# A change to a kernel

A Trainium2 kernel in Tile for eight cores. Each change is traced through the code before it is run; then its result is given, and at the end why.

## The inputs

From the reference program:

~~~python
D_MODEL = 2048
BATCH = 1
SEQ = 256
DEPTH = 2
HEAD_DIM = 128
N_A = DEPTH // 2
N_B = DEPTH - N_A
N_HEADS_A = 12
N_KV_A = 2
HPG_A = N_HEADS_A // N_KV_A
CMP_LEN = 32
CMP_STRIDE = 16
CMP_HIDDEN = 256
SLC_BLK = 64
N_SEL = 16
WIN_A = 512
Q_BLK_A = 64
DIL_CONFIGS = ((128, 1), (512, 4), (2048, 16))
N_DIL_GROUPS = len(DIL_CONFIGS)
DIL_HEADS = 4
N_KV_B = DIL_HEADS
Q_BLK_B = 128
N_MEM = 256
N_MEM_HEADS = 4
D_FF = -(-(8 * D_MODEL) // (3 * 256)) * 256
ROPE_THETA = 10000.0
EPS = 1e-6
NEG_INF = -1e30
TINY = 1e-30
A_Q = N_HEADS_A * HEAD_DIM
A_KV = 6 * N_KV_A * HEAD_DIM
A_GATE = 3 * N_HEADS_A
MEM_Q = N_MEM_HEADS * HEAD_DIM
A_IN = A_Q + A_KV + A_GATE + MEM_Q
A_OUT_IN = A_Q + MEM_Q
B_Q = N_DIL_GROUPS * DIL_HEADS * HEAD_DIM
B_IN = B_Q + MEM_Q
B_OUT_IN = DIL_HEADS * HEAD_DIM + MEM_Q
kernel_name = "yoco_nsa_dilated_mem_swiglu"
~~~

The reference program's inputs, by name, type and shape, before any split over the cores:

~~~text
x: bfloat16 [1, 256, 2048]
mem: bfloat16 [1, 256, 2048]
a_norm_attn: bfloat16 [1, 2048]
a_w_in: bfloat16 [1, 2048, 3620]
a_gate_bias: bfloat16 [1, 36]
a_cmp_pe_k: bfloat16 [1, 32, 128]
a_cmp_w1_k: bfloat16 [1, 4096, 256]
a_cmp_w2_k: bfloat16 [1, 256, 128]
a_cmp_pe_v: bfloat16 [1, 32, 128]
a_cmp_w1_v: bfloat16 [1, 4096, 256]
a_cmp_w2_v: bfloat16 [1, 256, 128]
a_norm_mem: bfloat16 [1, 2048]
a_w_mem_kv: bfloat16 [1, 2048, 1024]
a_w_out: bfloat16 [1, 2048, 2048]
a_norm_ffn: bfloat16 [1, 2048]
a_w_gate: bfloat16 [1, 2048, 5632]
a_w_up: bfloat16 [1, 2048, 5632]
a_w_down: bfloat16 [1, 5632, 2048]
kv_norm: bfloat16 [2048]
w_kv_shared: bfloat16 [2048, 1024]
b_norm_attn: bfloat16 [1, 2048]
b_w_in: bfloat16 [1, 2048, 2048]
b_norm_mem: bfloat16 [1, 2048]
b_w_mem_kv: bfloat16 [1, 2048, 1024]
b_w_out: bfloat16 [1, 1024, 2048]
b_norm_ffn: bfloat16 [1, 2048]
b_w_gate: bfloat16 [1, 2048, 5632]
b_w_up: bfloat16 [1, 2048, 5632]
b_w_down: bfloat16 [1, 5632, 2048]
final_norm: bfloat16 [2048]
~~~

## The kernel

This version passes the check below. Parts that the changes do not touch are left out, as marked.

~~~python
import numpy as np
import ml_dtypes
import concourse.bass as bass
from concourse import mybir
S8 = ("core_a", "core_b", "hbm")
BF = mybir.dt.bfloat16
H = mybir.dt.float16
HS = 1.0 / 16
F32 = mybir.dt.float32
ACT = mybir.ActivationFunctionType
OP = mybir.AluOpType
X = mybir.AxisListType.X
G8 = [list(range(8))]
D = 2048
KT = 16
T = 128
FF = 704
# ... lines 18 to 45 left out
def _consts():
# ... lines 47 to 51 left out
    for c in range(8):
        for h in range(2):
# ... lines 54 to 64 left out
            for g, (w, r) in enumerate(((128, 1), (512, 4), (2048, 16))):
# ... lines 66 to 71 left out
    for c in range(8):
        f = [c < 6, c not in (2, 3), c < 4]
        for i, v in enumerate(f):
# ... lines 75 to 82 left out
def kernel(tc, ins, outs):
    nc = tc.nc
    out = outs[0]
    V, A, P, PE = nc.vector, nc.scalar, nc.gpsimd, nc.tensor
# ... lines 87 to 94 left out
    with tc.sbuf_pool(name="sb", bufs=1) as sb, tc.sbuf_pool(name="wk", bufs=2) as wk, \
            tc.psum_pool(name="ps", bufs=1) as ps, tc.manual_schedule():
# ... lines 97 to 103 left out
        def ldw(o, i):
            depth = depths[0]
            d = nc.sync.dma_start(out=o, in_=i)
            if len(chain) >= depth:
                tc.add_manual_dep(d.ins, chain[-depth].ins.name, SY, reason="paced load")
            chain.append(d)
            return d
        def bank(name, dt=F32):
            return ps.tile([128, 512 if dt == F32 else 1024], dt, name=name, tag="b", bufs=8)
        early2 = sb.tile([128, 2 * KT * FF], BF, name="early2", tag="wgu")
        xin = [early2[:, D * h:D * h + D] for h in range(2)]
        ident = sb.tile([128, 128], BF, name="ident")
        gsrc0 = sb.tile([16, 128], BF, name="gsrc0")
        gsrc = sb.tile([86, 128], BF, name="gsrc")
# ... lines 118 to 126 left out
        lds(ident[:], id_d[:, :])
# ... lines 128 to 130 left out
        wkt = sb.tile([128, KT, 128], BF, name="wkt")
        ok_ = sp * 128 + ((sp + 2) // 8) * 256 + 1536
        ld(wkt[:], win[:, :, bass.ds(ok_, 128)])
        wv = sb.tile([128, KT, 64], BF, name="wv")
        ov = sp * 64 + (sp // 4) * 256 + 2304
        ld(wv[:], win[:, :, bass.ds(ov, 64)])
        pes = sb.tile([8, 128], BF, name="pes")
# ... lines 138 to 141 left out
        wq = sb.tile([128, KT, 256], BF, name="wq")
# ... lines 143 to 147 left out
        memin = [early[:, 8192 + 2048 * h:10240 + 2048 * h].bitcast(BF) for h in range(2)]
        for h in range(2):
            ldw(memin[h], ins["mem"][0, 128 * h:128 * h + 128, :])
        for i in range(3, 5):
            ld_gain(i)
        xo = wk.tile([128, 2, 256], BF, name="xo", tag="qc")
        w1 = sb.tile([128, 2, 4, 256], BF, name="w1")
        w2 = sb.tile([128, 2, 2, 128], BF, name="w2")
        for i, n in enumerate("kv"):
            ldw(w1[:, i], ins[f"a_cmp_w1_{n}"][0].rearrange("(l p) c -> p l c", p=128))
        wg = sb.tile([128, KT, 36], BF, name="wg")
        ldw(wg[:], win[:, :, 3072:3108])
        ld(xo[:], ins["x"][0, :, bass.ds(sp * 256, 256)].rearrange("(t p) c -> p t c", p=128))
        ld_gain(5)
        wmem = [sb.tile([128, KT, 128], BF, name="wmema", tag="wmem"), sb.tile([128, KT, 128], BF, name="wmemb", tag="wkt")]
        def load_wmem(l):
            src = ins["ab"[l] + "_w_mem_kv"][0].rearrange("(k p) c -> p k c", p=128)
            for k in range(0, KT, 4):
                ldw(wmem[l][:, k:k + 4], src[:, k:k + 4])
                if l == 0 and k == 4:
                    ld_gain(6)
                    ld_gain(7)
        def load_wout(l):
            kt = 16 if l == "a" else 8
            t = sb.tile([128, kt, 256], BF, name=f"wout{l}", tag="wq")
            src = ins[f"{l}_w_out"][0].rearrange("(k p) c -> p k c", p=128)
# ... lines 174 to 188 stand in the diff
            for k in range(5):
                for j in range(2):
                    ldw(wdt[:, k, 1024 * j:1024 * j + 1024], ds_[128 * k:128 * k + 128, 1024 * j:1024 * j + 1024])
            ldw(wdt[0:64, 5, :], ds_[640:704, :])
            return wdt
        load_wmem(0)
        gb = sb.tile([1, 36], BF, name="gb")
        ld(gb[:], ins["a_gate_bias"][:, :])
        hm = sb.tile([96, 6], F32, name="hm")
        ld(hm[:], hm_d[:, :])
        masks = sb.tile([128, MEND], BF, name="masks")
# ... lines 200 to 209 stand in the diff
        V.tensor_copy(identh[:], ident[:])
        ones_r = sb.tile([1, 128], BF, name="ones_r")
        V.memset(ones_r[:], 1.0)
        ones_c = sb.tile([128, 1], BF, name="ones_c")
        V.memset(ones_c[:], 1.0)
        mhalf = sb.tile([128, 1], F32, name="mhalf")
        V.memset(mhalf[:], -0.5)
        onesf = sb.tile([128, 128], F32, name="onesf")
        V.memset(onesf[:], 1.0)
        exp6 = sb.tile([32, 2, 96], F32, name="exp6")
        for h in range(2):
            V.tensor_copy(exp6[:, h].rearrange("p (a b) -> p a b", a=6), ident[0:32, 16 * h:16 * h + 16].unsqueeze(1).to_broadcast([32, 6, 16]))
        ones8 = onesf[0:8, :]
        def warm(n):
            p = bank("warm")
            for _ in range(n):
                PE.matmul(p[:, 0:512], lhsT=ident[:], rhs=ident[:].unsqueeze(1).to_broadcast([128, 4, 128]), start=True, stop=True)
# ... lines 227 to 231 left out
        def g_at_rows():
            tp = bank("tpg", BF)
            PE.transpose(tp[:, 0:16], gsrc0[:], ident[0:16, 0:16])
            V.tensor_copy(g_at[:], tp[:, 0:16])
        gains = sb.tile([128, 86], F32, name="gains")
        def gain_rows():
            tp = bank("tpg", BF)
            PE.transpose(tp[:, 0:86], gsrc[:], ident[0:86, 0:86])
            V.tensor_copy(gains[:], tp[:, 0:86])
        _, g_mem, g_kv, g_b, g_memb = (gains[:, 16 * i:16 * i + 16] for i in range(5))
        g_ffa, g_ffb, g_fin = (gains[:, 80 + 2 * i:82 + 2 * i] for i in range(3))
        def rope_base(i, h):
            t = wk.tile([128, 2, 128], F32, name="rt", tag="rt", bufs=4)
            tok = slice(128 * h, 128 * h + 128)
            P.tensor_scalar(out=t[:, 0], in0=cs[:, 0, tok], scalar1=fl[:, 2 * i:2 * i + 1], scalar2=fl[:, 2 * i + 1:2 * i + 2],
                            op0=OP.mult, op1=OP.add)
            P.tensor_scalar(out=t[:, 1], in0=cs[:, 1, tok], scalar1=fl[:, 2 * i:2 * i + 1], scalar2=None, op0=OP.mult)
            return t
        def rope_scale(t, rb):
            V.tensor_tensor(out=t[:], in0=t[:], in1=rb.unsqueeze(1).to_broadcast([128, 2, 128]), op=OP.mult)
        def bcast_col(col, dst):
            dgf = wk.tile([128, 128], F32, name="dgf", tag="rb", bufs=1)
            V.tensor_scalar(out=dgf[:], in0=ident[:], scalar1=col, scalar2=None, op0=OP.mult)
            p = bank("rbp")
            PE.matmul(p[:, 0:128], lhsT=onesf[:], rhs=dgf[:], start=True, stop=True)
            V.tensor_copy(dst, p[:, 0:128])
# ... lines 258 to 265 left out
        hT = [sb.tile([128, 2, T], F32, name=f"hT{h}") for h in range(2)]
        rxb, rxc, xb, rta = {}, {}, {}, {}
        def prep_x(h):
            tok = slice(128 * h, 128 * h + 128)
            ss = wk.tile([128, 4], F32, name="ssx")
            if h == 0:
                V.scalar_tensor_tensor(out=sqj.rearrange("p (k t) -> p k t", k=KT), in0=xin[h].rearrange("p (k t) -> p k t", k=KT), scalar=1.0,
                                       in1=xin[h].rearrange("p (k t) -> p k t", k=KT), op0=OP.mult, op1=OP.mult, accum_out=ss[:, 0:1])
            banks = []
            for j in range(2):
                tpx = bank("tpx", BF).rearrange("p (k t) -> p k t", k=8)
                for k in range(8):
                    PE.transpose(tpx[:, k], xin[h][:, 128 * (8 * j + k):128 * (8 * j + k) + 128], ident[:])
# ... lines 279 to 281 left out
            for k in range(KT):
                A.activation(out=xT[:, k, tok], in_=banks[k // 8][:, k % 8], func=ACT.Copy, scale=g_at[:, k:k + 1])
            xb[h] = (banks, ss)
        def prep_sq(h):
            A.activation(out=sqj.rearrange("p (k t) -> p k t", k=KT), in_=xin[h].rearrange("p (k t) -> p k t", k=KT), func=ACT.Square, accum_out=xb[h][1][:, 0:1])
        def prep_lo(h, k0, k1):
            tok = slice(128 * h, 128 * h + 128)
            for k in range(k0, k1):
                V.scalar_tensor_tensor(out=xlo[:, k, tok], in0=xb[h][0][k // 8][:, k % 8], scalar=g_at[:, k:k + 1], in1=xT[:, k, tok], op0=OP.mult, op1=OP.subtract)
        def prep_r1(h):
            ss = xb[h][1]
            rc_ = sb.tile([128, 1], F32, name=f"rxc{h}")
            V.tensor_scalar(out=ss[:, 1:2], in0=ss[:, 0:1], scalar1=1.0 / D, scalar2=EPS, op0=OP.mult, op1=OP.add)
            P.tensor_tensor(out=rc_[:], in0=ss[:, 1:2], in1=mhalf[:], op=OP.pow)
            rxc[h] = rc_
        def prep_r2(h):
            rb_ = wk.tile([128, 128], F32, name=f"rxb{h}", tag=f"r{h}", bufs=1)
# ... lines 299 to 302 left out
        def blend(pst, n, dst):
            tb = wk.tile([128, 256], H, name="blt", tag="blt", bufs=1)
            A.activation(out=tb[:, 0:n * 128], in_=pst, func=ACT.Copy)
            tq = bank("tpb", H)
            for i in range(n):
                PE.transpose(tq[:, 128 * i:128 * i + 128], tb[:, 128 * i:128 * i + 128], identh[:])
            V.tensor_scalar(out=dst, in0=tq[:, 0:n * 128], scalar1=fl[:, 5:6], scalar2=None, op0=OP.mult)
            V.scalar_tensor_tensor(out=dst, in0=tb[:, 0:n * 128], scalar=fl[:, 4:5], in1=dst, op0=OP.mult, op1=OP.add)
        def fold(t, g, dve=KT):
            for k in range(KT):
                if k < dve:
                    A.activation(out=t[:, k].bitcast(H), in_=t[:, k], func=ACT.Copy, scale=g[:, k:k + 1])
                else:
                    V.tensor_scalar(out=t[:, k].bitcast(H), in0=t[:, k], scalar1=g[:, k:k + 1], scalar2=None, op0=OP.mult)
                yield
        mshs = {}
        def mem_norm_a(h):
            tok = slice(128 * h, 128 * h + 128)
            src = memin[h]
            ss = wk.tile([128, 2], F32, name="ss")
            A.activation(out=sqj.rearrange("p (k t) -> p k t", k=KT), in_=src.rearrange("p (k t) -> p k t", k=KT), func=ACT.Square, accum_out=ss[:, 0:1])
            mshs[h] = ss
        def mem_norm_r(h):
            ss = mshs[h]
            V.tensor_scalar(out=ss[:, 1:2], in0=ss[:, 0:1], scalar1=1.0 / D, scalar2=EPS, op0=OP.mult, op1=OP.add)
            P.tensor_tensor(out=ss[:, 1:2], in0=ss[:, 1:2], in1=mhalf[:], op=OP.pow)
# ... lines 329 to 331 left out
        def mem_norm_c(h):
            tok = slice(128 * h, 128 * h + 128)
            sh = memin[h].bitcast(H)
            for j in range(2):
                tpx = bank("tph", H).rearrange("p (k t) -> p k t", k=8)
                for k in range(8):
                    PE.transpose(tpx[:, k], sh[:, 128 * (8 * j + k):128 * (8 * j + k) + 128], identh[:])
                A.activation(out=mT(h, j), in_=tpx, func=ACT.Copy)
        def mem_mm(l):
            p = bank("mkv")
# ... lines 342 to 345 left out
        def mem_kv(l, dst):
            blend(mem_mm(l)[:, 0:256], 2, dst)
        def rope(pst, n, tab):
            a = wk.tile([128, 2, 128], F32, name="ra", tag="ra")
            b = wk.tile([128, 2, 128], F32, name="rb", tag="rb", bufs=1)
            p3 = pst.rearrange("p (i t) -> p i t", i=n)
            co, si = (tab[:, j].unsqueeze(1).to_broadcast([128, n, 128]) for j in range(2))
            V.tensor_tensor(out=b[0:64, 0:n], in0=p3[64:128], in1=si[64:128], op=OP.mult)
            V.tensor_tensor(out=b[64:128, 0:n], in0=p3[0:64], in1=si[0:64], op=OP.mult)
            V.tensor_tensor(out=a[:, 0:n], in0=p3, in1=co, op=OP.mult)
            return a, b
        def bcast(cc, sem, o, i, **kw):
            inc = cc.remote_dma_broadcast_einops(o, i, remote_sem=sem, **kw)
            cc.wait_inc(sem, inc, acquire=[o])
        class Stat:
            def __init__(self, ssall, name):
                self.ss, self.name = ssall, name
            def a(self):
                p = bank("str")
                PE.matmul(p[:, 0:1], lhsT=self.ss, rhs=ones8[:, 0:1], start=True, stop=True)
                rc = wk.tile([128, 2], F32, name="rcs", tag="rc")
                V.tensor_scalar(out=rc[:, 0:1], in0=p[:, 0:1], scalar1=HS * HS / D, scalar2=HS * HS * EPS, op0=OP.mult, op1=OP.add)
                P.tensor_tensor(out=rc[:, 1:2], in0=rc[:, 0:1], in1=mhalf[:], op=OP.pow)
                self.dgf = wk.tile([128, 128], F32, name="dgf", tag="rb", bufs=1)
                V.tensor_scalar(out=self.dgf[:], in0=ident[:], scalar1=rc[:, 1:2], scalar2=None, op0=OP.mult)
            def b(self):
                self.r = wk.tile([128, 128], F32, name=self.name, tag="r" + self.name[-1], bufs=1)
                p = bank("rbp")
                PE.matmul(p[:, 0:128], lhsT=onesf[:], rhs=self.dgf[:], start=True, stop=True)
                V.tensor_copy(self.r[:], p[:, 0:128])
        def xtile(l, n, h, shape, dt=H):
            return sb.tile(shape, dt, name=f"{n}_all{l}{h}", tag=f"{n}_all{h}")
        def send_h(cc, sems, h, gain, dst, ssdst):
            hsrc = hT[h]
            hb = wk.tile([128, 2, T], H, name="hb", tag="hb", bufs=1)
            sqt = wk.tile([128, 2, T], BF, name="sqt", tag="sqt", bufs=1)
            if gain is None:
                V.tensor_scalar(out=hb[:], in0=hsrc[:], scalar1=HS, scalar2=None, op0=OP.mult)
            else:
                for f in range(2):
# ... lines 386 to 397 stand in the diff
                for k in range(nh):
# ... lines 399 to 465 stand in the diff
                                kk = 128 if k < 5 else 64
                                PE.matmul(p[:, 128 * i:128 * i + 128], lhsT=wdt[0:kk, k, c0:c0 + 128], rhs=act[0:kk, k],
                                          start=(k == 0 and i == 0), stop=(k == 5 and i == 3))
                    o = part[:, 4 * s4:4 * s4 + 4].rearrange("p a t -> p (a t)")
                    if s4 == 0:
                        A.activation(out=o, in_=p[:], func=ACT.Copy)
                    else:
                        V.tensor_copy(o, p[:])
                        bcast(cc, sems[f], dn[f], part[:], rearrange="R p S t -> S p R t")
                    yield
        def dn_fin(dn, h):
            p = bank("df")
            for f in range(2):
                for rr in range(8):
                    PE.matmul(p[:, 128 * f:128 * f + 128], lhsT=identh[:], rhs=dn[f][:, rr], start=(rr == 0), stop=(rr == 7))
            V.scalar_tensor_tensor(out=hT[h][:], in0=p[:, 0:256].rearrange("p (f t) -> p f t", f=2), scalar=1.0 / HS, in1=hT[h][:], op0=OP.mult, op1=OP.add)
        def mem_attn(qpads, kvm, osend, nh0):
            sc = bank("scm")
            for m in range(4):
                for i, qp in enumerate(qpads):
                    PE.matmul(sc[32 * m:32 * m + 32, 0:256], lhsT=qp[:, m], rhs=kvm[:, m, :], start=(i == 0), stop=(i == len(qpads) - 1))
            yield
            st = wk.tile([128, 4], F32, name="stm", tag="stm")
            V.reduce_max(out=st[:, 0:1], in_=sc[:, 0:256], axis=X)
            V.tensor_scalar(out=st[:, 1:2], in0=st[:, 0:1], scalar1=-SCALE, scalar2=None, op0=OP.mult)
            pm = wk.tile([128, 256], H, name="pmm", tag="pmm")
            A.activation(out=pm[:], in_=sc[:, 0:256], func=ACT.Exp, scale=SCALE, bias=st[:, 1:2], accum_out=st[:, 2:3])
            yield
# ... lines 494 to 496 left out
            pt = bank("ptm")
            for kt in range(2):
                PE.matmul(pt[:, 128 * kt:128 * kt + 128], lhsT=pm[:, 128 * kt:128 * kt + 128], rhs=dg[:], start=True, stop=True)
            yield
            pts = wk.tile([128, 2, 128], H, name="ptsm", tag="ptsm")
            A.activation(out=pts[:].rearrange("p a b -> p (a b)"), in_=pt[:, 0:256], func=ACT.Copy)
            po = bank("pom")
# ... lines 504 to 507 left out
            yield
            V.tensor_copy(osend[:, nh0:nh0 + 4, :].rearrange("p a b -> p (a b)"), po[:, 0:64])
        ba = {}
        for h in range(2):
            ba["q", h] = xtile("a", "q", h, [128, 8, 4, 16])
            ba["kv", h] = xtile("a", "kv", h, [128, 8, 2, 128])
            ba["v", h] = xtile("a", "v", h, [128, 8, 64])
            ba["o", h] = xtile("a", "o", h, [128, 8, 16, 16])
            ba["hg", h] = xtile("a", "hg", h, [128, 8, 2, T])
            ba["ss", h] = xtile("a", "ss", h, [8, T], F32)
            ba["hid", h] = xtile("a", "hid", h, [128, 8, 64])
        for f in range(2):
            ba["dn", 0, f] = xtile("a", f"dn{f}", 0, [128, 8, T])
        ba["h2", 0] = xtile("a", "h2", 0, [128, 8, 2, T])
        ba["ss2", 0] = xtile("a", "ss2", 0, [8, T], F32)
        ba["mem"] = sb.tile([128, 8, 256], H, name="mem_alla", tag="mem_all")
        def run(g):
            for _ in g:
                pass
# ... lines 527 to 530 left out
        with tc.collective(replica_groups=G8, shared_outs=[t[:] for t in ba.values()], sems=19) as cc:
            sem = iter(cc.sems)
# ... lines 533 to 538 left out
            warm(6)
            pkv = {}
            def kv_mm(h):
                tok = slice(128 * h, 128 * h + 128)
                p = bank("kvp")
                for i, xx in enumerate((xT, xlo)):
# ... lines 545 to 549 left out
            def kv_ev(h):
# ... lines 551 to 554 left out
                V.tensor_tensor(out=a[:, 0], in0=a[:, 0], in1=b[:, 0], op=OP.add)
                A.activation(out=kvs[:, 0], in_=a[:, 0], func=ACT.Copy)
                A.activation(out=vs[:], in_=p[:, 128:192], func=ACT.Copy, scale=rxc[h][:])
                yield
                V.tensor_tensor(out=kvs[:, 1], in0=a[:, 0], in1=kvs[:, 0], op=OP.subtract)
                bcast(cc, next(sem), ba["kv", h][:], kvs[:], repeat="R p w f -> S p R w f")
                bcast(cc, next(sem), ba["v", h][:], vs[:], repeat="R p f -> S p R f")
            pqa = {}
            def q_mm(h, heads=(0, 1)):
                tok = slice(128 * h, 128 * h + 128)
                if 0 in heads:
                    pqa[h] = bank("qp")
                p = pqa[h]
                for i in heads:
                    for j, xx in enumerate((xT, xlo)):
                        for k in range(KT):
                            PE.matmul(p[:, 128 * i:128 * i + 128], lhsT=wq[:, k, 128 * i:128 * i + 128], rhs=xx[:, k, tok], start=(k == 0 and j == 0), stop=(k == KT - 1 and j == 1))
            def q_ev(h):
# ... lines 573 to 575 left out
                V.tensor_tensor(out=a[:], in0=a[:], in1=b[:], op=OP.add)
                a4 = a[:].rearrange("p i (s t) -> p i s t", s=8)
                qv = qs[:].rearrange("p s w i t -> p w i s t")
                A.activation(out=qv[:, 0], in_=a4, func=ACT.Copy)
                yield
                V.tensor_tensor(out=qv[:, 1], in0=a4, in1=qv[:, 0], op=OP.subtract)
                bcast(cc, next(sem), ba["q", h][:], qs[:].rearrange("p s w i t -> p s (w i) t"), rearrange="R p S i t -> S p R i t")
            def gate_mm():
                xq = wk.tile([128, KT, 32], H, name="xq", tag="xq", bufs=1)
                for h in range(2):
                    V.tensor_tensor(out=xq[:, :, 16 * h:16 * h + 16], in0=xT[:, :, bass.ds(vp * 16 + 128 * h, 16)],
                                    in1=rxb[h][:, bass.ds(vp * 16, 16)].unsqueeze(1).to_broadcast([128, KT, 16]), op=OP.mult)
                p = bank("gps")
                for k in range(KT):
                    PE.matmul(p[0:32, 0:36], lhsT=xq[:, k], rhs=wg[:, k], start=(k == 0), stop=False)
                PE.matmul(p[0:32, 0:36], lhsT=ones_r[0:1, 0:32], rhs=gb[:], start=False, stop=True)
                g16 = wk.tile([32, 36], F32, name="g16", tag="g16", bufs=1)
                V.tensor_copy(g16[:], p[0:32, 0:36])
                return g16
            def gate_ev(g16):
                p = bank("gps2")
# ... lines 597 to 605 left out
            def comp_hid(h):
# ... lines 607 to 626 left out
                bcast(cc, next(sem), ba["hid", h][:], hs[:], repeat="R p f -> S p R f")
            def attn_a(h):
# ... lines 629 to 659 left out
                th = wk.tile([128, 64], F32, name="thc", tag="thc", bufs=1)
# ... lines 661 to 684 left out
                V.reduce_max(out=mx[:, :, 0], in_=sc2[0:96, 0:32].rearrange("p (g b) -> p g b", g=2)[:, :, 0:nblk], axis=X)
                V.tensor_scalar(out=ng, in0=st[:, 0:6], scalar1=-1e20, scalar2=-SCALE, op0=OP.max, op1=OP.mult)
                prs = []
                prt = wk.tile([96, 2, 2, 256], H, name="pr", tag="prt")
                pc = wk.tile([96, 2, 16], H, name="pc", tag="pc")
                for g in range(2):
                    pr = prt[:, g]
                    for br in range(2):
                        A.activation(out=pr[:, br, 0:n], in_=scs[g][0:96, br * n:br * n + n], func=ACT.Exp, scale=SCALE, bias=ng[:, 3 * g + 1 + br:3 * g + 2 + br], accum_out=den[:, 3 * g + 1 + br:3 * g + 2 + br])
                    A.activation(out=pc[:, g, 0:nblk], in_=sc2[0:96, 16 * g:16 * g + nblk], func=ACT.Exp, scale=SCALE, bias=ng[:, 3 * g:3 * g + 1], accum_out=den[:, 3 * g:3 * g + 1])
                    prs.append(pr)
                yield
# ... lines 697 to 701 left out
                pt2 = bank("ptc")
                for g in range(2):
                    dg = wk.tile([96, 3, 96], H, name="dg", tag="dg")
                    V.tensor_tensor(out=dg[:], in0=identh[0:96, 0:96].unsqueeze(1).to_broadcast([96, 3, 96]),
                                    in1=sca[:, 3 * g:3 * g + 3].unsqueeze(2).to_broadcast([96, 3, 96]), op=OP.mult)
                    pt = bank("pta")
# ... lines 708 to 713 left out
                    A.activation(out=pq[:, 0:2 * nk].rearrange("p a b -> p (a b)"), in_=pt[:, 0:192 * nk], func=ACT.Copy)
                    pts.append(pq)
                yield
                pcs = wk.tile([16, 192], H, name="pcs", tag="pcs", bufs=1)
                V.tensor_copy(pcs[0:nblk], pt2[0:nblk, 0:192])
                po = bank("poa")
                for g in range(2):
                    og = po[:, 96 * g:96 * g + 96]
                    for br in range(2):
                        for kt in range(nk):
                            i = br * nk + kt
                            r0 = 2 * g + 4 * br
                            PE.matmul(og, lhsT=ba["v", kt][:, r0:r0 + 2].rearrange("p r f -> p (r f)"), rhs=pts[g][:, i], start=(i == 0), stop=False)
                    PE.matmul(og, lhsT=vc[0:nblk, 128 * g:128 * g + 128], rhs=pcs[0:nblk, 96 * g:96 * g + 96], start=False, stop=True)
                yield
                V.tensor_copy(os_[:, 0:12, :].rearrange("p a b -> p (a b)"), po[:, 0:192])
            osa = [sb.tile([128, 16, 16], H, name=f"osend{h}") for h in range(2)]
            def attn_a_mem(h):
                yield from mem_attn([qpad[h][:, 0], qpad[h][:, 1]], ba["mem"], osa[h], 12)
            def steps(g, n):
                for _ in range(n):
                    next(g)
            def weave(main, side, every):
                for i, _ in enumerate(main):
# ... lines 738 to 745 left out
            run(e)
# ... lines 747 to 755 left out
            run(e)
# ... lines 757 to 762 left out
            run(e)
            gain_rows()
            tp = bank("tpp", BF)
            PE.transpose(tp[:, 0:8], pes[:], ident[0:8, 0:8])
# ... lines 767 to 770 left out
            steps(fm, 4)
# ... lines 772 to 775 left out
            warm(8)
            steps(fm, 3)
# ... lines 778 to 780 left out
            run(e)
            mem_norm_c(1)
            steps(fm, 9)
# ... lines 784 to 789 left out
            bcast(cc, next(sem), ba["mem"][:], mss[0][:], repeat="R p f -> S p R f")
# ... lines 791 to 798 left out
            for h in range(2):
                tpx = bank("tpx", BF).rearrange("p (k t) -> p k t", k=8)
                for f in range(2):
                    PE.transpose(tpx[:, f], xo[:, h, 128 * f:128 * f + 128], ident[:])
                V.tensor_copy(hT[h][:], tpx[:, 0:2])
            run(a0)
            next(m0)
            run(m0)
            bcast(cc, next(sem), ba["o", 0][:], osa[0][:], repeat="R p n t -> S p R n t")
            next(a1)
            warm(6)
            rtb = [(rope_base(2, h), rope_base(0, h)) for h in range(2)]
            wdna = load_dn("a")
            ld(masks[:, MB0:], mk_d[bass.ds(sp, 1)].rearrange("a p f -> p (a f)")[:, MB0:])
            winb = sb.tile([128, KT, 256], BF, name="winb", tag="xT")
            for k in range(0, KT, 4):
                ldw(winb[:, k:k + 4], ins["b_w_in"][0].rearrange("(k p) c -> p k c", p=128)[:, k:k + 4])
            wkvb = sb.tile([128, KT, 128], BF, name="wkvb", tag="wkt")
            for k in range(0, KT, 4):
# ... lines 818 to 828 stand in the diff
            steps(G, 1)
            run(a1)
            next(m1)
            steps(G, 1)
            run(m1)
# ... lines 834 to 840 stand in the diff
                for f in (fm, fm, fm, fm, fq, fq):
                    next(f, None)
            run(fm)
            mem_kv(1, mss[1][:])
            woutb = load_wout("b")
            dna = [ba["dn", 0, f] for f in range(2)]
            fk = fold(wkvb, g_kv, 8)
# ... lines 848 to 862 stand in the diff
        bb["h2a"] = xtile("a", "h2", 1, [128, 8, 2, T])
        bb["ss2a"] = xtile("a", "ss2", 1, [8, T], F32)
        bb["o"] = sb.tile([128, 2, 8, 8, 16], H, name="o_allb", tag="w1")
        for h in range(2):
            bb["q", h] = xtile("b", "q", h, [128, 8, 2, 16])
            bb["kv", h] = sb.tile([128, 8, 128], H, name=f"kv_allb{h}", tag=f"dn{h}_all0")
            bb["hg", h] = sb.tile([128, 8, 2, T], H, name=f"hg_allb{h}", tag=f"o_all{h}")
            bb["ss", h] = sb.tile([8, T], F32, name=f"ss_allb{h}", tag=f"ss_all{h}")
            bb["dn", h] = sb.tile([128, 2, 8, T], H, name=f"dn_allb{h}", tag=f"kv_all{h}")
            bb["h2", h] = sb.tile([128, 8, 2, T], H, name=f"h2_allb{h}", tag=("hg_all0", "h2_all0")[h])
            bb["ss2", h] = sb.tile([8, T], F32, name=f"ss2_allb{h}", tag=("ss2_all0", "ss2_b1")[h])
        bb["mem"] = sb.tile([128, 8, 256], H, name="mem_allb", tag="mem_all")
        sB = [Stat(ba["ss2", 0][:], "rB0"), Stat(bb["ss2a"][:], "rB1")]
        h2a = [ba["h2", 0], bb["h2a"]]
        pk, pq = {}, {}
        def mm_k(h):
            hin = h2a[h]
            pk[h] = bank("kvb")
            for k in range(KT):
                PE.matmul(pk[h][:, 0:128], lhsT=wkvb[:, k].bitcast(H), rhs=hin[:, k // 2, k % 2], start=(k == 0), stop=(k == KT - 1))
        def mm_q(h):
            hin = h2a[h]
            pq[h] = bank("qb")
# ... lines 886 to 888 left out
        def ev_k(h):
            tk = rtb[h][0]
            rope_scale(tk, sB[h].r[:])
            a, b = rope(pk[h][:, 0:128], 1, tk)
            V.tensor_tensor(out=a[:, 0], in0=a[:, 0], in1=b[:, 0], op=OP.add)
            kvs = wk.tile([128, 128], H, name="kvsb", tag="kvs")
            blend(a[:, 0], 1, kvs[:])
            bcast(cc, next(sem), bb["kv", h][:], kvs[:], repeat="R p f -> S p R f")
        def ev_q(h):
            tq = rtb[h][1]
            rope_scale(tq, sB[h].r[:])
            qs = wk.tile([128, 8, 2, 16], H, name="qs", tag="qs")
            a, b = rope(pq[h][:, 0:256], 2, tq)
            V.tensor_tensor(out=qs[:].rearrange("p s i t -> p i s t"), in0=a[:].rearrange("p i (s t) -> p i s t", s=8),
                            in1=b[:].rearrange("p i (s t) -> p i s t", s=8), op=OP.add)
            bcast(cc, next(sem), bb["q", h][:], qs[:], rearrange="R p S i t -> S p R i t")
        def attn_b(h):
            qa = bb["q", h]
# ... lines 907 to 911 left out
            kvt = [bb["kv", i] for i in range(nk)]
            scs = []
            st = wk.tile([128, 16], F32, name="stb", tag="stb")
            for g in range(3):
                sc = bank("scb")
                PE.matmul(sc[:, 0:n], lhsT=ident[:], rhs=masks[:, moff + g * n:moff + g * n + n], start=True, stop=False)
# ... lines 918 to 922 left out
            ma = mem_attn([qpadb[h][:, 12:16]], bb["mem"], os_, 4)
            next(ma)
            yield
            for g in range(3):
                V.reduce_max(out=st[:, g:g + 1], in_=scs[g][:, 0:n], axis=X)
            V.reduce_max(out=st[:, 3:4], in_=st[:, 0:3], axis=X)
            V.tensor_scalar(out=st[:, 4:5], in0=st[:, 3:4], scalar1=-1e20, scalar2=-SCALE, op0=OP.max, op1=OP.mult)
            pr = wk.tile([128, 3, 256], H, name="prb", tag="prt")
            for g in range(3):
                A.activation(out=pr[:, g, 0:n], in_=scs[g][:, 0:n], func=ACT.Exp, scale=SCALE, bias=st[:, 4:5], accum_out=st[:, 5 + g:6 + g])
            next(ma)
            yield
            V.reduce_sum(out=st[:, 8:9], in_=st[:, 5:8], axis=X)
# ... lines 936 to 938 left out
            pt = bank("ptd")
            for kt in range(nk):
                for g in range(3):
                    PE.matmul(pt[:, 128 * kt:128 * kt + 128], lhsT=pr[:, g, 128 * kt:128 * kt + 128], rhs=dg[:], start=(g == 0), stop=(g == 2))
            next(ma)
            yield
            pts = wk.tile([128, 2, 128], H, name="ptsm", tag="ptsm")
            A.activation(out=pts[:].rearrange("p a b -> p (a b)")[:, 0:n], in_=pt[:, 0:n], func=ACT.Copy)
            next(ma)
            po = bank("pod")
            for hh in range(4):
                for kt in range(nk):
                    PE.matmul(po[:, 16 * hh:16 * hh + 16], lhsT=kvt[kt][:, 4 + hh, :], rhs=pts[:, kt, 32 * hh:32 * hh + 16], start=(kt == 0), stop=(kt == nk - 1))
            yield
            for _ in ma:
                pass
            V.tensor_copy(os_[:, 0:4, :].rearrange("p a b -> p (a b)"), po[:, 0:64])
            bcast(cc, next(sem), bb["o"][:, h], os_[:], repeat="R p n t -> S p R n t")
        mm_k(0)
        sB[0].a()
        next(G)
        with tc.collective(replica_groups=G8, shared_outs=[t[:] for t in bb.values()], sems=23) as cc:
            sem = iter(cc.sems)
            sB[0].b()
            mm_q(0)
# ... lines 964 to 969 stand in the diff
            b0, b1 = attn_b(0), attn_b(1)
# ... lines 971 to 978 stand in the diff
            next(b0)
            next(Dn)
            next(b0)
            next(Dn)
# ... lines 983 to 1021 stand in the diff
                p = bank("str")
                PE.matmul(p[:, 0:1], lhsT=bb["ss2", h][:], rhs=ones8[:, 0:1], start=True, stop=True)
                rc = wk.tile([128, 2], F32, name="rc", tag="rc")
                V.tensor_scalar(out=rc[:, 0:1], in0=p[:, 0:1], scalar1=HS * HS / D, scalar2=HS * HS * EPS, op0=OP.mult, op1=OP.add)
                P.tensor_tensor(out=rc[:, 1:2], in0=rc[:, 0:1], in1=mhalf[:], op=OP.pow)
                for j in range(2):
                    tpx = bank("tpf", H).rearrange("p (k t) -> p k t", k=8)
                    for k in range(8):
                        kk = 8 * j + k
                        PE.transpose(tpx[:, k], bb["h2", h][:, kk // 2, kk % 2], identh[:])
                    o = wk.tile([128, 1024], BF, name="fo", tag="part")[:]
                    i_ = tpx.rearrange("p a b -> p (a b)")
                    if j == 0:
                        A.activation(out=o, in_=i_, func=ACT.Copy, scale=rc[:, 1:2])
                    else:
                        V.tensor_scalar(out=o, in0=i_, scalar1=rc[:, 1:2], scalar2=None, op0=OP.mult)
                    nc.sync.dma_start(out=out[0, 128 * h:128 * h + 128, 1024 * j:1024 * j + 1024], in_=o)
            steps(Dn, 2)
# ... lines 1040 to 1044 stand in the diff
~~~

## The check

Each version is built for the chip and then run in the instruction-level simulator with its race detector on. The run must end, and the outputs must be finite and agree with the reference within bounds. A version can fail by a data race, a semaphore race, a deadlock, NaN or inf, wrong values, a read of memory that it has not written, or a refusal by the build. The simulator fills memory that was never written with NaN and refuses most reads of bytes that still belong to an earlier tile. Tile gives a tile its slot at its first write; tiles of one tag take their slots in the order in which the code first writes them, while other ready work may be reordered; a deadlock over slots is found when the kernel is built. The race detector takes semaphore waits and drains, with what follows from them, as order. Queue order serves between TensorE's matmuls and transposes, except in the row-tile case below; on another engine it does not order a compute instruction's write after an earlier compute instruction's read, whatever the distance. It also counts as data races, when nothing orders them, two engines on one PSUM bank and 32-partition quadrant, reads included; two matmuls from different row tiles of one tiling mode into one bank and quadrant; and two Pool instructions in which different Q7 cores both read or both write the same 16 partitions, the cores being counted from each operand's start partition. A wait on an engine's compute instruction covers its earlier compute instructions. Most reads of SBUF or PSUM bytes last written under another tensor's name are refused, padding included.

## Change 1, to the kernel above

~~~diff
--- before.py
+++ after.py
@@ -174,15 +174,26 @@
             for k in range(0, kt, 4):
                 ldw(t[:, k:k + 4], src[:, k:k + 4])
             return t
-        def new_gu(l):
-            t = sb.tile([128, 2 * KT * FF], BF, name=f"wgu{l}", tag="wgu")
-            return t[:].rearrange("p (k c) -> p k c", k=KT)
-        def load_gu(l, t, k0, k1):
+        GU = {}
+        gu_off = {"X": 0, "G0": 384, "U0": 640, "G1": 896, "U1": 1152}
+        def new_gu():
+            t = sb.tile([128, 2 * KT * FF], BF, name="wgu", tag="wgu")
+            for n, o in gu_off.items():
+                c = 384 if n == "X" else 256
+                GU[n] = t[:, KT * o:KT * (o + c)].rearrange("p (k c) -> p k c", k=KT)
+        def gu_tile(mt, k):
+            n, i = {0: ("G0", 0), 1: ("G0", 1), 2: ("G1", 0), 3: ("G1", 1), 4: ("X", 0), 5: ("X", 1), 6: ("X", 2),
+                    7: ("U0", 0), 8: ("U0", 1), 9: ("U1", 0), 10: ("U1", 1)}[mt]
+            return GU[n][:, k, 128 * i:128 * i + 128]
+        def load_gu(l, *names):
             gs = ins[f"{l}_w_gate"][0].rearrange("(k p) c -> p k c", p=128)
             us = ins[f"{l}_w_up"][0].rearrange("(k p) c -> p k c", p=128)
-            for k in range(k0, k1, 2):
-                ldw(t[:, k:k + 2, 0:FF], gs[:, k:k + 2])
-                ldw(t[:, k:k + 2, FF:2 * FF], us[:, k:k + 2])
+            for n in names:
+                parts = {"X": ((0, gs, 512, 192), (192, us, 0, 192)), "G0": ((0, gs, 0, 256),), "G1": ((0, gs, 256, 256),),
+                         "U0": ((0, us, 192, 256),), "U1": ((0, us, 448, 256),)}[n]
+                for k in range(0, KT, 4):
+                    for o, src, c, w in parts:
+                        ldw(GU[n][:, k:k + 4, o:o + w], src[:, k:k + 4, c:c + w])
         def load_dn(l):
             wdt = sb.tile([128, 6, D], BF, name=f"wdown{l}", tag="wdown")
             ds_ = ins[f"{l}_w_down"][0]
@@ -200,10 +211,10 @@
         ldw(masks[:, 0:MB0], mk_d[bass.ds(sp, 1)].rearrange("a p f -> p (a f)")[:, 0:MB0])
         for i, n in enumerate("kv"):
             ld(w2[:, i], ins[f"a_cmp_w2_{n}"][0].rearrange("(t p) c -> p t c", p=128))
-        wgua = new_gu("a")
-        load_gu("a", wgua, 0, 4)
+        new_gu()
+        load_gu("a", "X", "G0")
         wouta = load_wout("a")
-        load_gu("a", wgua, 4, KT)
+        load_gu("a", "U0", "G1", "U1")
         depths[0] = 2
         load_wmem(1)
         identh = sb.tile([128, 128], H, name="identh")
@@ -386,12 +397,14 @@
                     V.tensor_scalar(out=hb[:, f], in0=hsrc[:, f], scalar1=gain[:, f:f + 1], scalar2=HS, op0=OP.mult, op1=OP.mult)
             A.activation(out=sqt[:], in_=hsrc[:], func=ACT.Square)
             bcast(cc, sems[0], dst, hb[:], repeat="R p f t -> S p R f t")
-            p = bank("sts")
-            for f in range(2):
-                PE.matmul(p[0:1, 0:T], lhsT=ones_c[:], rhs=sqt[:, f], start=(f == 0), stop=(f == 1))
-            s1 = wk.tile([1, T], F32, name="s1", tag="s1", bufs=1)
-            A.activation(out=s1[:], in_=p[0:1, 0:T], func=ACT.Copy)
-            bcast(cc, sems[1], ssdst, s1[:], repeat="R p f -> S (R p) f")
+            def sums():
+                p = bank("sts")
+                for f in range(2):
+                    PE.matmul(p[0:1, 0:T], lhsT=ones_c[:], rhs=sqt[:, f], start=(f == 0), stop=(f == 1))
+                s1 = wk.tile([1, T], F32, name="s1", tag="s1", bufs=1)
+                A.activation(out=s1[:], in_=p[0:1, 0:T], func=ACT.Copy)
+                bcast(cc, sems[1], ssdst, s1[:], repeat="R p f -> S (R p) f")
+            return sums
         def out_proj(h, o, w, nh):
             p = bank("op")
             for f in range(2):
@@ -399,67 +412,92 @@
                     PE.matmul(p[:, 128 * f:128 * f + 128], lhsT=w[:, k, 128 * f:128 * f + 128], rhs=o[:, :, k, :], start=(k == 0), stop=(k == nh - 1))
             V.tensor_tensor(out=hT[h][:], in0=hT[h][:], in1=p[:, 0:256].rearrange("p (f t) -> p f t", f=2), op=OP.add)
         acts = {}
-        def gu_gen(h, w, rhs, stat):
+        def gu_gen(h, rhs, stat):
             act = wk.tile([128, 6, T], H, name="act", tag="act")
             acts[h] = act
             bk = {}
-            def slot(mt):
-                n, i = {5: "U0", 6: "U1", 7: "U2", 8: "U3", 0: "G0", 1: "G1", 2: "G2", 3: "G3", 9: "W0", 10: "W1", 4: "W2"}[mt]
+            slots = {5: "U0", 6: "U1", 7: "U2", 8: "U3", 0: "G0", 1: "G1", 2: "G2", 3: "G3", 9: "W0", 4: "W2", 10: "Z0"}
+            def mm(mt):
+                n, i = slots[mt]
                 if n not in bk:
                     bk[n] = bank("gu" + n).rearrange("p (i t) -> p i t", i=4)
-                return bk[n][:, int(i)]
+                o = bk[n][:, int(i)]
+                for k in range(KT):
+                    PE.matmul(o, lhsT=gu_tile(mt, k), rhs=rhs[:, k // 2, k % 2], start=(k == 0), stop=(k == KT - 1))
             lo, hi, al = slice(0, 64), slice(64, 128), slice(0, 128)
-            for pr, mts in enumerate(((5, 0, 6, 1, 7), (2, 8, 3, 9), (4, 10))):
-                for mt in mts:
-                    if mt == 0:
-                        stat.a()
-                    if mt == 7:
-                        stat.b()
-                    o = slot(mt)
-                    for k in range(KT):
-                        PE.matmul(o, lhsT=w[:, k, 128 * mt:128 * mt + 128], rhs=rhs[:, k // 2, k % 2], start=(k == 0), stop=(k == KT - 1))
-                    if mt != mts[-1]:
-                        yield
-                r = stat.r
+            def mulr(o, i, sl, n, dst, f32):
+                rb = stat.r[sl].unsqueeze(1).to_broadcast([sl.stop - sl.start, n, 128])
+                if f32:
+                    V.tensor_tensor(out=o[dst], in0=i, in1=rb, op=OP.mult)
+                else:
+                    V.scalar_tensor_tensor(out=o[dst], in0=i, scalar=0.5 * HS, in1=rb, op0=OP.mult, op1=OP.mult)
+            def gate(parts):
                 gr = wk.tile([128, 2, T], F32, name="gr", tag="gr", bufs=2)
-                ur = wk.tile([128, 2, T], H, name="ur", tag="ur", bufs=1)
+                for o, i, sl, n in parts:
+                    mulr(gr[:, o:o + n], i, sl, n, sl, True)
+                if len(parts) == 2:
+                    V.tensor_scalar(out=gr[hi, 1], in0=stat.r[hi], scalar1=0.0, scalar2=None, op0=OP.mult)
                 th = wk.tile([128, 2, T], F32, name="th", tag="th", bufs=1)
-                U, G, W = bk["U"], bk["G"], bk.get("W")
-                def mulr(o, i, sl, n, dst, f32):
-                    rb = r[sl].unsqueeze(1).to_broadcast([sl.stop - sl.start, n, 128])
-                    if f32:
-                        V.tensor_tensor(out=o[dst], in0=i, in1=rb, op=OP.mult)
-                    else:
-                        V.scalar_tensor_tensor(out=o[dst], in0=i, scalar=0.5 * HS, in1=rb, op0=OP.mult, op1=OP.mult)
-                if pr == 0:
-                    mulr(gr, G[:, 0:2], al, 2, al, True)
-                    A.activation(out=th[:], in_=gr[:], func=ACT.Tanh, scale=0.5)
-                    mulr(ur, U[hi, 0:2], hi, 2, lo, False)
-                    mulr(ur, U[lo, 1:3], lo, 2, hi, False)
-                elif pr == 1:
-                    mulr(gr, G[:, 2:4], al, 2, al, True)
-                    A.activation(out=th[:], in_=gr[:], func=ACT.Tanh, scale=0.5)
-                    mulr(ur, U[hi, 2:4], hi, 2, lo, False)
-                    mulr(ur[:, 0:1], U[lo, 3:4], lo, 1, hi, False)
-                    mulr(ur[:, 1:2], W[lo, 0:1], lo, 1, hi, False)
-                else:
-                    V.tensor_scalar(out=gr[hi, 1], in0=r[hi], scalar1=0.0, scalar2=None, op0=OP.mult)
-                    mulr(gr[:, 0:1], W[:, 2:3], al, 1, al, True)
-                    mulr(gr[:, 1:2], U[lo, 0:1], lo, 1, lo, True)
-                    A.activation(out=th[:], in_=gr[:], func=ACT.Tanh, scale=0.5)
-                    V.tensor_scalar(out=ur[hi, 1], in0=r[hi], scalar1=0.0, scalar2=None, op0=OP.mult)
-                    mulr(ur, W[hi, 0:2], hi, 2, lo, False)
-                    mulr(ur[:, 0:1], W[lo, 1:2], lo, 1, hi, False)
-                V.scalar_tensor_tensor(out=gr[:], in0=th[:], scalar=1.0, in1=gr[:], op0=OP.add, op1=OP.mult)
-                V.tensor_tensor(out=act[:, 2 * pr:2 * pr + 2], in0=gr[:], in1=ur[:], op=OP.mult)
-                yield
+                A.activation(out=th[:], in_=gr[:], func=ACT.Tanh, scale=0.5)
+                return gr, th
+            def silu(out, g):
+                V.scalar_tensor_tensor(out=out, in0=g[1][:], scalar=1.0, in1=g[0][:], op0=OP.add, op1=OP.mult)
+            def new_ur():
+                return wk.tile([128, 2, T], H, name="ur", tag="ur", bufs=1)
+            mm(5)
+            yield
+            stat.a()
+            mm(6)
+            yield
+            mm(4)
+            yield
+            stat.b()
+            mm(0)
+            yield
+            mm(1)
+            G, U, W = bk["G"], bk["U"], bk["W"]
+            g0 = gate([(0, G[:, 0:2], al, 2)])
+            yield
+            mm(7)
+            silu(g0[0][:], g0)
+            g2 = gate([(0, W[:, 2:3], al, 1), (1, U[lo, 0:1], lo, 1)])
+            yield
+            mm(8)
+            ur = new_ur()
+            mulr(ur, U[hi, 0:2], hi, 2, lo, False)
+            mulr(ur, U[lo, 1:3], lo, 2, hi, False)
+            V.tensor_tensor(out=act[:, 0:2], in0=g0[0][:], in1=ur[:], op=OP.mult)
+            silu(act[:, 4:6], g2)
+            yield
+            mm(2)
+            yield
+            mm(3)
+            g1 = gate([(0, G[:, 2:4], al, 2)])
+            ur = new_ur()
+            mulr(ur, U[hi, 2:4], hi, 2, lo, False)
+            mulr(ur[:, 0:1], U[lo, 3:4], lo, 1, hi, False)
+            silu(g1[0][:], g1)
+            yield
+            mm(9)
+            mulr(ur[:, 1:2], W[lo, 0:1], lo, 1, hi, False)
+            V.tensor_tensor(out=act[:, 2:4], in0=g1[0][:], in1=ur[:], op=OP.mult)
+            ur = new_ur()
+            mulr(ur[:, 0:1], W[hi, 0:1], hi, 1, lo, False)
+            yield
+            mm(10)
+            Z = bk["Z"]
+            mulr(ur[:, 0:1], Z[lo, 0:1], lo, 1, hi, False)
+            mulr(ur[:, 1:2], Z[hi, 0:1], hi, 1, lo, False)
+            V.tensor_tensor(out=act[:, 4], in0=act[:, 4], in1=ur[:, 0], op=OP.mult)
+            V.tensor_tensor(out=act[lo, 5], in0=act[lo, 5], in1=ur[lo, 1], op=OP.mult)
+            yield
         def dn_gen(cc, dn, sems, h, wdt):
             act = acts[h]
             for f in range(2):
                 part = wk.tile([128, 8, T], H, name="part", tag="part")
                 for s4 in range(2):
                     p = bank("dn")
-                    for ks in (range(5), (5,)):
+                    for ks in (range(4), (4,), (5,)):
                         for i in range(4):
                             c0 = 256 * (4 * s4 + i) + 128 * f
                             for k in ks:
@@ -818,11 +856,12 @@
                 ldw(wkvb[:, k:k + 4], ins["w_kv_shared"].rearrange("(k p) c -> p k c", p=128)[:, k:k + 4])
             next(m1)
             out_proj(0, ba["o", 0], wouta, 16)
-            send_h(cc, [next(sem), next(sem)], 0, g_ffa, ba["hg", 0][:], ba["ss", 0][:])
+            fs = send_h(cc, [next(sem), next(sem)], 0, g_ffa, ba["hg", 0][:], ba["ss", 0][:])
+            fs()
             next(a1)
             next(m1)
             sA = [Stat(ba["ss", h][:], f"rA{h}") for h in range(2)]
-            G = gu_gen(0, wgua, ba["hg", 0], sA[0])
+            G = gu_gen(0, ba["hg", 0], sA[0])
             steps(G, 1)
             next(a1)
             next(m1)
@@ -834,7 +873,9 @@
             bcast(cc, next(sem), ba["o", 1][:], osa[1][:], repeat="R p n t -> S p R n t")
             steps(G, 4)
             out_proj(1, ba["o", 1], wouta, 16)
-            send_h(cc, [next(sem), next(sem)], 1, g_ffa, ba["hg", 1][:], ba["ss", 1][:])
+            fs = send_h(cc, [next(sem), next(sem)], 1, g_ffa, ba["hg", 1][:], ba["ss", 1][:])
+            next(G)
+            fs()
             fm = fold(wmem[1], g_memb, 8)
             fq = fold(winb, g_b, 8)
             for _ in G:
@@ -848,15 +889,19 @@
             for _ in dn_gen(cc, [t[:] for t in dna], [next(sem), next(sem)], 0, wdna):
                 for f in (fq, fq, fk, fk, fk):
                     next(f, None)
-            G = gu_gen(1, wgua, ba["hg", 1], sA[1])
+            G = gu_gen(1, ba["hg", 1], sA[1])
             for _ in range(3):
                 next(G)
                 next(fk, None)
             dn_fin(dna, 0)
-            send_h(cc, [next(sem), next(sem)], 0, None, ba["h2", 0][:], ba["ss2", 0][:])
+            fs = send_h(cc, [next(sem), next(sem)], 0, None, ba["h2", 0][:], ba["ss2", 0][:])
             run(fq)
             run(fk)
-            steps(G, 3)
+            load_gu("b", "X")
+            next(G)
+            fs()
+            steps(G, 2)
+            load_gu("b", "G0")
         bb = {}
         for f in range(2):
             bb["dna", f] = xtile("a", f"dn{f}", 1, [128, 8, T])
@@ -964,6 +1009,7 @@
             ev_k(0)
             next(G)
             ev_q(0)
+            load_gu("b", "U0")
             next(G)
             bcast(cc, next(sem), bb["mem"][:], mss[1][:], repeat="R p f -> S p R f")
             next(G)
@@ -971,8 +1017,7 @@
             next(b0)
             run(G)
             next(b0)
-            wgub = new_gu("b")
-            load_gu("b", wgub, 0, KT)
+            load_gu("b", "G1", "U1")
             dnat = [bb["dna", f] for f in range(2)]
             Dn = dn_gen(cc, [t[:] for t in dnat], [next(sem), next(sem)], 1, wdna)
             next(Dn)
@@ -983,39 +1028,49 @@
             run(b0)
             next(Dn)
             out_proj(0, bb["o"][:, 0], woutb, 8)
-            send_h(cc, [next(sem), next(sem)], 0, g_ffb, bb["hg", 0][:], bb["ss", 0][:])
-            run(Dn)
+            fs = send_h(cc, [next(sem), next(sem)], 0, g_ffb, bb["hg", 0][:], bb["ss", 0][:])
             wdnb = load_dn("b")
             dn_fin(dnat, 1)
-            send_h(cc, [next(sem), next(sem)], 1, None, bb["h2a"][:], bb["ss2a"][:])
-            warm(5)
+            fs()
+            fs = send_h(cc, [next(sem), next(sem)], 1, None, bb["h2a"][:], bb["ss2a"][:])
+            warm(4)
+            fs()
+            warm(4)
+            sF = [Stat(bb["ss", h][:], f"rA{h}") for h in range(2)]
+            G = gu_gen(0, bb["hg", 0], sF[0])
+            steps(G, 1)
             mm_k(1)
             sB[1].a()
+            next(G)
+            sB[1].b()
             mm_q(1)
-            sB[1].b()
             ev_k(1)
+            next(G)
             ev_q(1)
-            sF = [Stat(bb["ss", h][:], f"rA{h}") for h in range(2)]
-            G = gu_gen(0, wgub, bb["hg", 0], sF[0])
-            steps(G, 3)
+            next(G)
+            next(b1)
+            next(G)
             next(b1)
             steps(G, 2)
             next(b1)
-            steps(G, 2)
+            next(G)
             next(b1)
-            steps(G, 1)
-            next(b1)
-            steps(G, 1)
+            next(G)
             run(b1)
             run(G)
             out_proj(1, bb["o"][:, 1], woutb, 8)
-            send_h(cc, [next(sem), next(sem)], 1, g_ffb, bb["hg", 1][:], bb["ss", 1][:])
+            fs = send_h(cc, [next(sem), next(sem)], 1, g_ffb, bb["hg", 1][:], bb["ss", 1][:])
             dnb = [[bb["dn", h][:, f] for f in range(2)] for h in range(2)]
-            run(dn_gen(cc, dnb[0], [next(sem), next(sem)], 0, wdnb))
-            G = gu_gen(1, wgub, bb["hg", 1], sF[1])
+            Dn = dn_gen(cc, dnb[0], [next(sem), next(sem)], 0, wdnb)
+            next(Dn)
+            fs()
+            run(Dn)
+            G = gu_gen(1, bb["hg", 1], sF[1])
             steps(G, 4)
             dn_fin(dnb[0], 0)
-            send_h(cc, [next(sem), next(sem)], 0, g_fin, bb["h2", 0][:], bb["ss2", 0][:])
+            fs = send_h(cc, [next(sem), next(sem)], 0, g_fin, bb["h2", 0][:], bb["ss2", 0][:])
+            next(G)
+            fs()
             run(G)
             Dn = dn_gen(cc, dnb[1], [next(sem), next(sem)], 1, wdnb)
             def final(h):
@@ -1040,5 +1095,6 @@
             final(0)
             run(Dn)
             dn_fin(dnb[1], 1)
-            send_h(cc, [next(sem), next(sem)], 1, g_fin, bb["h2", 1][:], bb["ss2", 1][:])
+            fs = send_h(cc, [next(sem), next(sem)], 1, g_fin, bb["h2", 1][:], bb["ss2", 1][:])
+            fs()
             final(1)
~~~

### Trace

1. The diff, in order.
 - `new_gu`, `gu_tile`, `load_gu`: one `wgu` tile, split into X, G0, U0, G1, U1 and loaded by name for both layers.
 - Preamble: `new_gu()`, then loads of X and G0, `wouta`, then U0, G1, U1.
 - `send_h`: the sum of squares (bank `sts`, `s1`, second broadcast) becomes a returned closure.
 - `gu_gen`: tile order 5, 6, 4, 0, 1, 7, 8, 2, 3, 9, 10; banks U, W, G, Z; tags `gr`, `th`, `ur`; `stat.a` in step 2 and `stat.b` in step 4.
 - `dn_gen`: k groups 0-3, 4, 5.
 - Layer a's tail: `fs()` placements and loads of layer b's X, G0, U0, then G1, U1 into the same tile.
 - Layer b: `run(Dn)` removed; `steps(G, 1)`, `mm_k(1)`, `sB[1].a()`, `next(G)`, `sB[1].b()`, `mm_q(1)`, `ev_k(1)`, `next(G)`, `ev_q(1)`, `next(G)` are interleaved, touching wk tag `rb` and PSUM tag `b`.

2. Weight layout. The old tile 4 is gate 512:640, tile 5 is gate 640:704 plus up 0:64, tile 6 is up 64:192. X holds gate 512:704 at 0 and up 0:192 at 192, so its columns 0:128, 128:256 and 256:384 are exactly those tiles. U0 is up 192:448 (tiles 7, 8) and U1 is up 448:704 (9, 10). Offsets end at 1152+256 = 1408 = 2*FF. All columns are written before use.

3. Does a load of layer b overwrite weights that layer a still needs? For `gu_gen(1)`, three `next(G)` cover tiles 5, 6, 4, and then X is loaded. `next(G)` does tile 0 and `steps(G, 2)` does 1 and 7, and then G0 is loaded. `next(G)` before the second collective does 8, and U0 is loaded later. G1 and U1 follow `run(G)`. Each load stands after the last matmul that reads its columns, so Tile's dependency on the same tile orders it.

4. `gu_gen` arithmetic. The first pair uses `U[hi, 0:2]` and `U[lo, 1:3]`: up 0:64, 128:192 and 64:128, 192:256. The second pair ends with `W[lo, 0:1]`, up 448:512. The third takes `W[hi, 0:1]` = up 512:576, `Z[lo, 0:1]` = 576:640 and `Z[hi, 0:1]` = 640:704. The unwritten `ur[hi, 1]` of the third `ur` is not read, since the product is on `act[lo, 5]`. The values are right. `act[hi, 5]` is 0, written through `gr[hi, 1]`, and `dn_gen` reads only 64 rows there.

5. Small rings in `gu_gen`. `th` has one slot: `silu(g0[0][:], g0)` reads it before the gate for g2 writes the next. g2's `th` is read in step 7 and g1's is written in step 9. `gr` has two slots and holds g0 and g2 until step 7. The `ur` tiles are each consumed before the next first write. No cycle there.

6. `dn_gen`. The start flag stays on k == 0, i == 0 alone, which per the Trainium skill's PSUM page clears the bits of the whole bank; the other three columns' first matmuls then overwrite and later ones add. k still runs 0 to 5 for each i, and stop is on the last matmul. Closed.

7. Is `run(Dn)` missed? `dn_gen` yields 2*2 = 4 times, and the fourth yield comes after the second broadcast. The printed order has `next(Dn)` four times before `out_proj(0, bb["o"][:, 0], woutb, 8)`. Nothing is left undone.

8. Does every `fs()` run before its sums are read? Layer a, half 0: at once, before `gu_gen(0)`. Half 1: after `next(G)`, before `gu_gen(1)`. For `ss2` of half 0, `fs()` is inside the first collective and before `sB[0].a()`. In layer b, `fs()` follows `dn_fin(dnat, 1)` and the next one follows `warm(4)`, both before `sF[0].a()` and `sB[1].a()`. `sqt` and `s1` have one slot each and every closure runs before the next `send_h`. Closed.

9. Tag `rb` in wk, one slot. Three kinds of tile share it: `self.dgf` in `Stat.a` (`tag="rb", bufs=1`), `dgf` in `bcast_col`, and `b` in `rope` (`tag="rb", bufs=1`). A `dgf` stays live from `a()`, where VectorE writes it, until `b()`, where TensorE reads it: `PE.matmul(p[:, 0:128], lhsT=onesf[:], rhs=self.dgf[:], ...)`. So no other `rb` tile can receive the slot between an `a()` and its `b()`.

10. That window in layer b, as written:
 - `steps(G, 1)`: tile 5.
 - `mm_k(1)`; `sB[1].a()` writes dgf1.
 - `next(G)`, step 2: `sF[0].a()` writes dgf2, then `mm(6)`.
 - `sB[1].b()` reads dgf1.
 - `mm_q(1)`; `ev_k(1)` calls `rope`, whose first VectorE write goes to `b[0:64, 0:n]`, a new `rb` tile; call it b3.
 - `next(G)`, step 3: `mm(4)`.
 - `ev_q(1)`: another `rope`, tile b4.
 - `next(G)`, step 4: `stat.b()` reads dgf2.

11. First nesting: dgf2 against dgf1. VectorE stops at the write of dgf2 until TensorE's matmul on dgf1 in `sB[1].b()`. Before that matmul TensorE has only the `str` matmul of `sF[0].a()` and `mm(6)`, and neither reads dgf2. If a bank is free, TensorE gets through, dgf1 is released and VectorE goes on. By itself this nesting is not a cycle.

12. Second nesting: b3 against dgf2. b3 needs the slot of dgf2, which is freed only by the matmul of `sF[0].b()` in step 4. Can that matmul run first? `ev_k(1)` goes on with `V.tensor_tensor(out=a[:, 0], in0=a[:, 0], in1=b[:, 0], op=OP.add)` and then `blend(a[:, 0], 1, kvs[:])`. `blend` copies `a[:, 0]` into `tb` on ScalarE, and `PE.transpose(tq[...], tb[...], identh[:])` reads `tb`. That transpose stands before step 4 in TensorE's program. It waits for ScalarE, which waits for the add on b3, which waits for the slot of dgf2, which waits for the matmul behind the transpose. The circle closes.

13. Could reordering save it? The whole is under `tc.manual_schedule()`. Apart from that, `tq` comes from `bank("tpb", H)` and the matmul of `sF[0].b()` writes `bank("rbp")`, both of tag `b`. Tiles of one tag are first written in code order, so `rbp` cannot be written before `tpb`, and `tpb` cannot be written before b3 exists. Hoisting the matmul alone is barred as well.

14. Why did the old order escape? It had `sB[1].a()`, `mm_q(1)`, `sB[1].b()`, then `ev_k(1)` and `ev_q(1)`, and only afterwards `gu_gen(0, wgub, ...)`. Every dgf was consumed before the next `rb` tile. Layer a's tail still obeys this: `sA[1].b()` runs in step 4, before `sB[0].a()`, and `sB[0].b()` runs before `ev_k(0)`.

15. PSUM pressure. W is now live from step 3 instead of late, so G, U, W hold three banks beside `attn_b`. Some bank users of `attn_b` and `mm_q` are left out, so no total is formed; this would at most add another deadlock of the same kind.

16. Weighing. The weight map, activation algebra, reload points and split sums all hold. The `rb` slot circle does not depend on timing: dgf2 is live from step 2 to step 4, and `ev_k(1)` needs the one slot in between while TensorE's way to the release leads through `ev_k(1)`. It should be met when the kernel is built, before any value is computed. The forecast is a deadlock over slots.

Verdict before the run: it deadlocks (chance of passing: 4 in 100).

### Result

The version deadlocked.

~~~text
concourse.bass_interp.DeadlockException: Deadlock detected!
Tile rb_2508 (needed by I-2509, InstTensorTensor from kernel.py::364) is waiting for a slot of tag 'rb' (without tag= or offset=, a tile's tag is its name) of pool 'wk' (bufs=1); all of that tag's slots are held by dgf_2451.
If the tiles on a line above must be live at the same time, raise bufs= for their tag or give some of them another tag.
Core 0, ins I-2510, InstTensorTensor from kernel.py::365 deadlocked waiting for instruction I-2509, InstTensorTensor from kernel.py::364 to start in instruction I-2510
Core 0, ins I-2511, InstTensorTensor from kernel.py::366 deadlocked waiting for instruction I-2510, InstTensorTensor from kernel.py::365 to start in instruction I-2511
Core 0, ins I-2511, InstTensorTensor from kernel.py::366 deadlocked waiting for instruction I-2509, InstTensorTensor from kernel.py::364 to start in instruction I-2511
Core 0, ins I-2512, InstTensorTensor from kernel.py::938 deadlocked waiting for instruction I-2510, InstTensorTensor from kernel.py::365 to complete in instruction I-2512
Core 0, ins I-2512, InstTensorTensor from kernel.py::938 deadlocked waiting for instruction I-2509, InstTensorTensor from kernel.py::364 to complete in instruction I-2512
Core 0, ins I-2512, InstTensorTensor from kernel.py::938 deadlocked waiting for instruction I-2511, InstTensorTensor from kernel.py::366 to complete in instruction I-2512
Core 0, ins I-2515, InstActivation from kernel.py::316 deadlocked waiting for instruction I-2512, InstTensorTensor from kernel.py::938 to complete in instruction I-2515
Core 0, ins I-2515, InstActivation from kernel.py::316 deadlocked waiting for instruction I-2511, InstTensorTensor from kernel.py::366 to complete in instruction I-2515
Core 0, ins I-2517, InstMatmult from kernel.py::319 deadlocked waiting for instruction I-2515, InstActivation from kernel.py::316 to complete in instruction I-2517
Core 0, ins I-2518, InstTensorScalarPtr from kernels/t
~~~

## Trying a fix

Steps 10 and 12 of the trace found this fault: rb_2508 is b3, the `rope` tile of `ev_k(1)`, and dgf_2451 is dgf2, from `sF[0].a()`, holding the one slot of 'rb'; I-2515 and I-2517 are the copy and transpose of `blend`. The message is cut at its end.

~~~diff
--- before.py
+++ after.py
@@ -1042,11 +1042,9 @@
             mm_k(1)
             sB[1].a()
-            next(G)
+            mm_q(1)
             sB[1].b()
-            mm_q(1)
             ev_k(1)
-            next(G)
             ev_q(1)
-            next(G)
+            steps(G, 3)
             next(b1)
             next(G)
~~~

dgf1 is read before the first `rope`, both `rope` tiles are consumed before `sF[0].a()`, and dgf2 is read before any later `rb` tile. No tile or semaphore is added. At the first `next(b1)`, U, W and G plus three `scb` banks and `scm` make seven of eight banks, if the left-out lines take none. A race or deadlock in the remaining new order, hidden so far, is the main risk. Chance of passing: 80 in 100.

The patched version passed the check.

The run confirms that the stated order clears the `rb` circle and that no race or second deadlock shows behind it; it was not run on a chip. The patch cures the fault. It gives up the interleaving of tiles 6 and 4 with layer b's statistics and ropes, while `steps(G, 1)` still precedes `mm_k(1)`. The forecast's bank margin, which sets left-out lines aside, is not counted by the pass.

## Why change 1 failed

A one-slot tile keeps its slot until its reader has run. A new tile of that tag may therefore not stand where the way to that reader, here on TensorE, leads through the new tile's own write or result. The rule comes from slot allocation at the first write together with TensorE's program order.

The earlier order finished `ev_k(1)` and `ev_q(1)` before `gu_gen` wrote its `dgf`, so no `rope` tile fell between `stat.a()` and `stat.b()`.

On a chip. The build stops while the instructions are being ordered, so no program exists and nothing reaches a chip.

The trace in hindsight. Step 12 decided it, with steps 9 and 10 supplying the shared tag and the order. Step 11 rightly kept the first nesting apart: moving `sB[1].b()` alone would not have helped. Step 15 left the PSUM total open. The patched version passes with its own bank order at this place. The weight layout, `gu_gen`'s arithmetic, `dn_gen`'s groups and the preamble's and layer a's loads of steps 2 to 8 are unchanged there and pass the check.

To carry over. When a generator is interleaved with other work, list every tile that it keeps live across a `yield`, and check whether anything run in between takes a tile of the same tag when no slot is left, and whether the releasing instruction waits, by data or by its engine's order, for that new tile's write or for its consumers.
